# Transformer layer: differential, decayed and dilated attention, squared-ReLU feed-forward, final norm

A Trainium2 kernel in Tile, and a series of changes to it. Each change is traced through the code, then its result is given.

The kernel normalises 1024 rows and keeps the transposed result in 16 `hT` tiles as high and low F32R parts. `dense_stream` is a generator that projects queries, keys and values unit by unit through `ps_d` into `up` and `vp`. `attend_A`, `attend_B` and `attend_C` compute the attention of those units with tiles from `qp`, `pp`, `tp`, `sp` and three other PSUM pools. `paced` interleaves the two streams: each attention yield adds a `PACE` weight to `due[0]`, which is spent on dense steps, and `late` holds each `after` back by one `before`. Results pass through `mix_d` and `mxc` to the output projection, the second norm, the feed-forward loop and the final norm. The framework inserts the semaphores, and the slots of each tag go out in the order of first writes.

## The inputs

The reference program's inputs, by name, type and shape:

~~~text
x: float32 [1, 1024, 1024]
norm1_g: float32 [1, 1024]
w_in: float32 [1, 1024, 4616]
b_f: float32 [1, 8]
lam_q1: float32 [1, 32]
lam_k1: float32 [1, 32]
lam_q2: float32 [1, 32]
lam_k2: float32 [1, 32]
diff_norm_g: float32 [1, 64]
w_o: float32 [1, 1024, 1024]
norm2_g: float32 [1, 1024]
w_1: float32 [1, 1024, 4096]
w_2: float32 [1, 4096, 1024]
rel_bias: float32 [32, 16]
final_g: float32 [1024]
~~~

## The kernel

This version passes the check below.

~~~python
import math
from contextlib import ExitStack
import numpy as np
import concourse.bass as bass
import concourse.tile as tile
from concourse import bass_utils, mybir
from concourse._compat import with_exitstack
F32 = mybir.dt.float32
F32R = mybir.dt.float32r
AF = mybir.ActivationFunctionType
ALU = mybir.AluOpType
PSUM = bass.MemoryType.PSUM
DRAM = bass.MemoryType.DRAM
P = 128
S = 1024
DM = 1024
DFF = 4096
NB = 8
NEG = -1e30
EPS = 1e-6
BIG = 3e38
PACE = {"A": 0.4, "B": 0.5, "C": 1.0}
A_OFF = 0
B_OFF = 768
F_OFF = 2304
C_OFF = 2312
DILS = (1, 4, 16)
VA = 1151
VC = 383
VG3 = 127
VOFF = (VA, VA + VC, VA + 2 * VC)
VL = VA + 2 * VC + VG3
def _bucket(dist):
    d = np.maximum(dist, 0)
    df = np.maximum(d, 1).astype(np.float32)
    large = 16 + (np.log(df / np.float32(16)) / np.float32(math.log(2048 / 16))
                  * np.float32(16)).astype(np.int32)
    return np.where(d < 16, d, np.minimum(large, 31))
def _onehot():
    oh = np.zeros((33, VL), np.float32)
    def put(off, n, j, ok, dil):
        b = _bucket(j * dil)
        for i in range(n):
            oh[b[i] if ok[i] else 32, off + i] = 1.0
    j = 1023 - np.arange(VA)
    put(0, VA, j, j >= 0, 1)
    j = 255 - np.arange(VC)
    for g in range(2):
        put(VOFF[g], VC, j, (j >= 0) & (j <= 128), DILS[g])
    j = 63 - np.arange(VG3)
    put(VOFF[2], VG3, j, j >= 0, DILS[2])
    return oh
def dap(ap, offset, dims):
    return bass.AP(tensor=ap.tensor, offset=ap.offset + offset, ap=dims)
@with_exitstack
def trunk_kernel(ctx, tc, x, norm1_g, w_in, b_f, lam_q1, lam_k1, lam_q2, lam_k2,
                 diff_norm_g, w_o, norm2_g, w_1, w_2, rel_bias, final_g, onehot, out):
    nc = tc.nc
    V, G, A, T = nc.vector, nc.gpsimd, nc.scalar, nc.tensor
    dma = nc.sync.dma_start
    x = x[0]
    out = out[0]
    w_in, w_o, w_1, w_2 = w_in[0], w_o[0], w_1[0], w_2[0]
    def pool(name, bufs, space=None):
        kw = {} if space is None else dict(space=space)
        return ctx.enter_context(tc.tile_pool(name=name, bufs=bufs, **kw))
    const = pool("const", 1)
    hp = pool("hp", 16)
    up = pool("up", 10)
    pp = pool("pp", 4)
    qp = pool("qp", 8)
    wp = pool("wp", 4)
    rp = pool("rp", 2)
    vp = pool("vp", 6)
    tp = pool("tp", 4)
    sp = pool("sp", 2)
    ps_d = pool("ps_d", 2, PSUM)
    ps_s = pool("ps_s", 2, PSUM)
    ps_t = pool("ps_t", 2, PSUM)
    ps_o = pool("ps_o", 2, PSUM)
    dp = pool("dp", 1, DRAM)
    def htile(shape, dt, name):
        return hp.tile(shape, dt, tag="h", name=name)
    def utile(shape, dt, name):
        return up.tile(shape, dt, tag="u", name=name)
    def ptile(shape, dt, name):
        return pp.tile(shape, dt, tag="p", name=name)
    def qtile(shape, dt, name):
        return qp.tile(shape, dt, tag="q", name=name)
    def wtile(shape, dt, name):
        return wp.tile(shape, dt, tag="w", name=name)
    def rtile(shape, name):
        return rp.tile(shape, F32, tag="r", name=name)
    def vtile(shape, dt, name):
        return vp.tile(shape, dt, tag="v", name=name)
    def ttile(shape, name):
        return tp.tile(shape, F32, tag="t", name=name)
    def stile(shape, name, bufs=None):
        kw = {} if bufs is None else dict(bufs=bufs)
        return sp.tile(shape, F32, tag=name, name=name, **kw)
    state = {}
    ident = const.tile([P, P], F32, name="ident")
    G.memset(ident, 0.0)
    G.affine_select(out=ident, in_=ident, pattern=[[-1, P]], compare_op=ALU.not_equal,
                    fill=1.0, base=0, channel_multiplier=1)
    ident_r = const.tile([P, P], F32R, name="ident_r")
    V.tensor_copy(ident_r, ident)
    above = ttile([P, P], "above")
    G.memset(above, 0.0)
    G.affine_select(out=above, in_=above, pattern=[[-1, P]], compare_op=ALU.is_ge,
                    fill=NEG, base=0, channel_multiplier=1)
    above_r = const.tile([P, P], F32R, name="above_r")
    V.tensor_copy(above_r, above)
    def newton_rsqrt(y, t, w, eng):
        eng.tensor_tensor(w, y, y, op=ALU.mult)
        eng.tensor_tensor(w, w, t, op=ALU.mult)
        eng.tensor_scalar(w, w, -0.5, 1.5, op0=ALU.mult, op1=ALU.add)
        eng.tensor_tensor(y, y, w, op=ALU.mult)
    def row_rstd(src, junk):
        ss = stile([P, 1], "ss", 3)
        A.activation(junk, src, AF.Square, accum_out=ss)
        t = stile([P, 1], "nt", 3)
        V.tensor_scalar(t, ss, 1.0 / DM, EPS, op0=ALU.mult, op1=ALU.add)
        y = stile([P, 1], "ny", 3)
        w = stile([P, 1], "nw", 3)
        A.activation(w, t, AF.Sqrt)
        V.reciprocal(y, w)
        newton_rsqrt(y, t, w, V)
        return y
    def bcast_row(vec, n, name):
        t = ttile([P, n], name)
        dma(t, dap(vec, 0, [[0, P], [1, n]]))
        return t
    def norm_transpose(sb, src, g_bc, dst, name):
        xh = ptile([P, DM], F32, name)
        y = row_rstd(src, xh)
        V.scalar_tensor_tensor(xh, src, y, g_bc, op0=ALU.mult, op1=ALU.mult)
        half, c0 = sb // 4, (sb % 4) * P
        for q in range(2):
            pt = ps_t.tile([P, 512], F32, tag="t", name="pt")
            for k in range(4):
                kk = 4 * q + k
                T.transpose(pt[:, k * P:(k + 1) * P], xh[:, kk * P:(kk + 1) * P], ident)
            for k2 in range(2):
                src_ps = pt[:, k2 * 256:(k2 + 1) * 256].rearrange("p (k s) -> p k s", k=2)
                hi = dst[0][half][2 * q + k2][:, :, c0:c0 + P]
                lo = dst[1][half][2 * q + k2][:, :, c0:c0 + P]
                A.activation(hi, src_ps, AF.Copy)
                V.tensor_tensor(lo, src_ps, hi.bitcast(F32), op=ALU.subtract)
    def split_tiles(name):
        return [[[htile([P, 2, 512], F32R, f"{name}{l}{h}{k}") for k in range(4)]
                 for h in range(2)] for l in range(2)]
    g1_bc = bcast_row(norm1_g, DM, "g1_bc")
    hT = split_tiles("hT")
    for sb in range(NB):
        xt = vtile([P, DM], F32, "xt")
        dma(xt, x[sb * P:(sb + 1) * P, :])
        norm_transpose(sb, xt, g1_bc, hT, "xh")
    rb = const.tile([33, 16], F32, name="rb")
    G.memset(rb[32:33, :], NEG)
    nc.scalar.dma_start(rb[0:32, :], rel_bias)
    vec_d = dp.tile([16, VL], F32, name="vec_d")
    for c in range(4):
        n = min(512, VL - 512 * c)
        oh = qtile([33, 512], F32, "oh")
        nc.scalar.dma_start(oh[:, :n], onehot[:, 512 * c:512 * c + n])
        pv = ps_o.tile([P, 512], F32, tag="o", name="pv")
        T.matmul(pv[:16, :n], rb, oh[:, :n], start=True, stop=True)
        vs = qtile([16, 512], F32, "vs")
        V.tensor_copy(vs[:, :n], pv[:16, :n])
        nc.scalar.dma_start(vec_d[:, 512 * c:512 * c + n], vs[:, :n])
    rep = []
    for off, n, r0, rows in ((0, VA, 0, P), (VOFF[0], VC, 4, P), (VOFF[1], VC, 8, P),
                             (VOFF[2], VG3, 12, 64)):
        t = dp.tile([rows, 4, n], F32, name=f"rep{r0}")
        nc.scalar.dma_start(t[:, :, :], dap(vec_d[:, :], r0 * VL + off,
                                            [[0, rows], [VL, 4], [1, n]]))
        rep.append(t)
    def toeplitz(dst, r, h, n, rows, width):
        a = rep[r][:, :, :]
        nc.scalar.dma_start(dst, dap(a, h * n + rows - 1, [[4 * n - 1, rows], [1, width]]))
    lams = ttile([P, 6, 32], "lams")
    for i, v in enumerate((lam_q1, lam_k1, lam_q2, lam_k2)):
        nc.scalar.dma_start(lams[:, i, :], dap(v, 0, [[0, P], [1, 32]]))
    lam_init = 0.8 - 0.6 * math.exp(-0.3 * 0)
    ldot = const.tile([P, 2], F32, name="ldot")
    for i in range(2):
        V.tensor_tensor_reduce(out=lams[:, 4 + i, :], in0=lams[:, 2 * i, :], in1=lams[:, 2 * i + 1, :],
                               scale=1.0, scalar=0.0, op0=ALU.mult, op1=ALU.add,
                               accum_out=ldot[:, i:i + 1])
    lexp = const.tile([P, 2], F32, name="lexp")
    A.activation(lexp, ldot, AF.Exp)
    nlam = const.tile([P, 1], F32, name="nlam")
    V.tensor_tensor(nlam, lexp[:, 0:1], lexp[:, 1:2], op=ALU.subtract)
    V.tensor_scalar(nlam, nlam, lam_init, -1.0, op0=ALU.add, op1=ALU.mult)
    dg2 = const.tile([P, 1], F32, name="dg2")
    for hh in range(2):
        nc.scalar.dma_start(dg2[hh * 64:(hh + 1) * 64, :], dap(diff_norm_g, 0, [[1, 64], [1, 1]]))
    bf_bc = const.tile([P, 8], F32, name="bf_bc")
    nc.scalar.dma_start(bf_bc, dap(b_f, 0, [[0, P], [1, 8]]))
    mix_d = dp.tile([768, S], F32, name="mix_d")
    mx = [[None] * 4, [None] * 4]
    def load_split(src_rows, shape, name):
        raw = rtile(shape, "raw")
        dma(raw, src_rows)
        wh = wtile(shape, F32R, name + "h")
        wl = wtile(shape, F32R, name + "l")
        A.activation(wh, raw, AF.Copy)
        G.tensor_tensor(wl, raw, wh.bitcast(F32), op=ALU.subtract)
        return wh, wl
    def proj_T(c0, evac):
        wh, wl = load_split(w_in[:, c0:c0 + P].rearrange("(k p) n -> p k n", p=P), [P, 8, P], "wq")
        for half in range(2):
            ps = ps_d.tile([P, 512], F32, tag="d", name="psd")
            for k in range(8):
                hh = hT[0][half][k // 2][:, k % 2, :]
                hl = hT[1][half][k // 2][:, k % 2, :]
                T.matmul(ps, wh[:, k, :], hh, start=(k == 0), stop=False)
                T.matmul(ps, wh[:, k, :], hl, start=False, stop=False)
                T.matmul(ps, wl[:, k, :], hh, start=False, stop=(k == 7))
                if k % 2:
                    if k == 7:
                        evac(ps, half)
                    yield 1.3
    def proj_v(c0, nf, f_out=None):
        nv = 256 + nf
        ws = []
        for kh in range(2):
            rows = w_in[kh * 512:(kh + 1) * 512, c0:c0 + nv].rearrange("(k p) n -> p k n", p=P)
            ws.append(load_split(rows, [P, 4, nv], "wv"))
        vt = [[], []]
        per = 1 if nf else 2
        for sb in range(NB):
            half, s0 = sb // 4, (sb % 4) * P
            if sb % 4 == 0:
                for p in range(2):
                    vt[p].append(vtile([P, 4, 256], F32R, "vt"))
            if sb % per == 0:
                ps = ps_d.tile([P, 512], F32, tag="d", name="psd")
            dst = ps[:, (sb % per) * 256:(sb % per) * 256 + nv]
            for k in range(8):
                wh, wl = ws[k // 4]
                hh = hT[0][half][k // 2][:, k % 2, s0:s0 + P]
                hl = hT[1][half][k // 2][:, k % 2, s0:s0 + P]
                T.matmul(dst, hh, wh[:, k % 4, :], start=(k == 0), stop=False)
                T.matmul(dst, hh, wl[:, k % 4, :], start=False, stop=False)
                T.matmul(dst, hl, wh[:, k % 4, :], start=False, stop=(k == 7))
                if k == 3:
                    yield 1.3
            if sb % per == per - 1:
                b0 = sb % 4 - (per - 1)
                for p in range(2):
                    o = vt[p][half][:, b0:b0 + per, :].rearrange("p s (h t d) -> p s h t d", h=2, t=2)
                    i = ps[:, :per * 256].rearrange("p (s h d) -> p s h d", s=per, d=64)
                    i = i[:, :, 2 * p:2 * p + 2, :]
                    A.activation(o[:, :, :, 0, :], i, AF.Copy)
                    V.tensor_tensor(o[:, :, :, 1, :], i, o[:, :, :, 0, :].bitcast(F32),
                                    op=ALU.subtract)
                if nf:
                    V.tensor_tensor(f_out[:, sb, :], ps[:, 256:264], bf_bc, op=ALU.add)
            yield 1.3
        return vt
    def proj_A(c0, scale, dst):
        hi = utile([P, S], F32R, "ahi")
        lo = utile([P, S], F32R, "alo")
        def evac(ps, half):
            cs = slice(half * 512, (half + 1) * 512)
            A.activation(hi[:, cs], ps, AF.Copy, scale=scale)
            V.scalar_tensor_tensor(lo[:, cs], ps, scale, hi[:, cs].bitcast(F32),
                                   op0=ALU.mult, op1=ALU.subtract)
        yield from proj_T(c0, evac)
        dma(dst[0], hi.bitcast(F32))
        dma(dst[1], lo.bitcast(F32))
    def stack_A(src, u, swap):
        st = utile([P, S], F32R, "sa")
        base = 32 * u * S
        for r in range(2):
            dims = [[0, 2], [S, 32], [1, S]] if not swap else [[P * S, 2], [S, 32], [1, S]]
            dma(st[64 * r:64 * r + 64, :].bitcast(F32),
                dap(src, base + (0 if swap else r * P * S), dims))
        return st
    def permuted(ps_rows, dst_rows, half, dil):
        if dil == 1:
            return ps_rows, dst_rows[:, half * 512:(half + 1) * 512]
        nj = 512 // dil
        i = ps_rows.rearrange("p (j r) -> p r j", r=dil)
        o = dst_rows.rearrange("p (r j) -> p r j", r=dil)[:, :, half * nj:(half + 1) * nj]
        return i, o
    def stack_q(c0, dil):
        qs = [utile([P, S], F32R, "qs") for _ in range(2)]
        def evac(ps, half):
            for hh in range(2):
                own, oth = slice(hh * 64, hh * 64 + 64), slice(64 - hh * 64, 128 - hh * 64)
                i, o = permuted(ps[own, :], qs[hh][own, :], half, dil)
                A.activation(o, i, AF.Copy, scale=0.125)
                i, o2 = permuted(ps[own, :], qs[hh][oth, :], half, dil)
                V.scalar_tensor_tensor(o2, i, 0.125, o.bitcast(F32), op0=ALU.mult, op1=ALU.subtract)
        yield from proj_T(c0, evac)
        return qs
    def stack_k(c0, dil):
        kh = [utile([P, S], F32R, "kh") for _ in range(2)]
        kl = utile([P, S], F32R, "kl")
        def evac(ps, half):
            for hh in range(2):
                own = slice(hh * 64, hh * 64 + 64)
                i, o = permuted(ps[own, :], kh[hh][own, :], half, dil)
                A.activation(o, i, AF.Copy)
                i, o2 = permuted(ps[own, :], kl[own, :], half, dil)
                V.tensor_tensor(o2, i, o.bitcast(F32), op=ALU.subtract)
        yield from proj_T(c0, evac)
        for hh, t in enumerate(kh):
            own, oth = slice(hh * 64, hh * 64 + 64), slice(64 - hh * 64, 128 - hh * 64)
            dma(t[oth, :].bitcast(F32), t[own, :].bitcast(F32))
        return kh, kl
    def qk_mats(qs, kh, kl, hh, cols):
        own = slice(hh * 64, hh * 64 + 64)
        return [(qs[hh][:, cols], kh[hh]), (qs[hh][own, cols], kl[own, :])]
    def transposed(blocks):
        n = P * len(blocks)
        pt = ps_t.tile([P, 512], F32, tag="t", name="pt")
        for i, b in enumerate(blocks):
            T.transpose(pt[:, i * P:(i + 1) * P], b, ident)
        hi = qtile([P, 512], F32R, "pTh")
        lo = qtile([P, 512], F32R, "pTl")
        A.activation(hi[:, :n], pt[:, :n], AF.Copy)
        V.tensor_tensor(lo[:, :n], pt[:, :n], hi[:, :n].bitcast(F32), op=ALU.subtract)
        return hi, lo
    def prow(wq):
        return qtile([P, 512], F32, "prow") if wq <= 512 else ptile([P, S], F32, "prow")
    def out_sum(po, n, dst, view=lambda a: a):
        u = stile([64, 256], "u", 2)
        A.activation(u[:, :n], po[64:128, :n], AF.Copy)
        V.tensor_tensor(dst, view(po[0:64, :n]), view(u[:, :n]), op=ALU.add)
    def pv_block(po, cols, vt, kb, h, pT, c0, n, first, last):
        lhs = vt[kb // 4][:, kb % 4, h * P:(h + 1) * P]
        for part in range(2):
            T.matmul(po[:, cols:cols + n], lhs, pT[part][:, c0:c0 + n],
                     start=(first and part == 0), stop=(last and part == 1))
    def causal_pv(ip, rows, vt, h, dst):
        po = ps_o.tile([P, 512], F32, tag="o", name="po")
        def turn(m):
            k0, k1 = 2 * m * P, (2 * m + 1) * P
            blocks = [rows[0][:, k0:k0 + P], rows[1][:, k0:k0 + P]]
            if m < ip:
                blocks.append(rows[0][:, k1:k1 + P])
            blocks.append(rows[1][:, k1:k1 + P])
            return transposed(blocks)
        nxt = turn(0)
        yield
        for m in range(ip + 1):
            pT = nxt
            if m < ip:
                nxt = turn(m + 1)
                yield
            pv_block(po, 0, vt, 2 * m, h, pT, 0, 256, m == 0, False)
            if m == ip:
                pv_block(po, P, vt, 2 * m + 1, h, pT, 256, P, False, True)
            else:
                pv_block(po, 0, vt, 2 * m + 1, h, pT, 256, 256, False, False)
        out_sum(po, 256, dst)
        yield
    def softmax_row(pt, mats, table, wq, acc, mask=False):
        for ch in range((wq + 511) // 512):
            n = min(512, wq - 512 * ch)
            s = ps_s.tile([P, 512], F32, tag="s", name="s")
            diag = mask and 512 * ch + n == wq
            for i, (q, k) in enumerate(mats):
                T.matmul(s[:, :n], q, k[:, 512 * ch:512 * ch + n],
                         start=(i == 0), stop=(not diag and i == len(mats) - 1))
            if diag:
                T.matmul(s[:, n - P:n], ident_r, above_r, start=False, stop=True)
            V.tensor_tensor_reduce(out=pt[:, 512 * ch:512 * ch + n], in0=s[:, :n],
                                   in1=table[:, 512 * ch:512 * ch + n], scale=-1.0,
                                   scalar=BIG if ch == 0 else acc[:, ch - 1:ch],
                                   op0=ALU.add, op1=ALU.min, accum_out=acc[:, ch:ch + 1])
            yield
        nch = (wq + 511) // 512
        A.activation(pt[:, :wq], pt[:, :wq], AF.Exp, bias=acc[:, nch - 1:nch], scale=-1.0,
                     accum_out=acc[:, 2:3])
    half_ones = const.tile([P, P], F32, name="half_ones")
    G.memset(half_ones, 0.0)
    for hh in range(2):
        G.memset(half_ones[hh * 64:(hh + 1) * 64, hh * 64:(hh + 1) * 64], 1.0 / 64)
    aqk_d = dp.tile([2, 2, 2, P, S], F32, name="aqk_d")
    def project_A(p):
        yield from proj_A(A_OFF + p * P, 32 ** -0.5, aqk_d[0, p])
        yield from proj_A(A_OFF + 256 + p * P, 1.0, aqk_d[1, p])
    def stacks_A(h):
        return [[stack_A(aqk_d[i, h // 2], 2 * (h % 2) + c, i == 1) for c in range(2)]
                for i in range(2)]
    def attend_A(h, qk, vt):
        qs, ks = qk
        p, hh = h // 2, h % 2
        box = {}
        def before(ip):
            if ip == 0:
                if hh == 0:
                    state["oa", p] = ttile([P, S], "oa")
                box["tab"] = ttile([P, S], "tab")
                toeplitz(box["tab"], 0, h, VA, P, S)
            rows = []
            for qi in (2 * ip, 2 * ip + 1):
                wq = (qi + 1) * P
                acc = stile([P, 2, 3], "acc", 6)
                ps = []
                for c in range(2):
                    pt = prow(wq)
                    yield from softmax_row(pt, [(qs[c][:, qi * P:(qi + 1) * P], ks[c])],
                                           box["tab"][:, 896 - P * qi:], wq, acc[:, c, :])
                    ps.append(pt)
                r = stile([P, 2], "rec", 6)
                V.reciprocal(r, acc[:, :, 2])
                V.tensor_tensor(r[:, 1:2], r[:, 1:2], nlam, op=ALU.mult)
                G.tensor_scalar(ps[1][:, :wq], ps[1][:, :wq], r[:, 1:2], 1.0,
                                op0=ALU.mult, op1=ALU.mult)
                V.scalar_tensor_tensor(ps[0][:, :wq], ps[0][:, :wq], r[:, 0:1], ps[1][:, :wq],
                                       op0=ALU.mult, op1=ALU.add)
                rows.append(ps[0])
            return rows
        def after(ip, rows):
            oa = state["oa", p]
            yield from causal_pv(ip, rows, vt[p], hh,
                                 oa[hh * 64:(hh + 1) * 64, ip * 256:(ip + 1) * 256])
            if ip == 3 and hh == 1:
                norm_A(p, oa)
        for ip in range(4):
            yield (lambda ip=ip: before(ip)), (lambda rows, ip=ip: after(ip, rows))
    def norm_A(p, oa):
        t = ptile([P, S], F32, "nat")
        y = ptile([P, S], F32, "nay")
        w = ptile([P, S], F32, "naw")
        G.tensor_tensor(w, oa, oa, op=ALU.mult)
        for half in range(2):
            cs = slice(half * 512, (half + 1) * 512)
            pm = ps_s.tile([P, 512], F32, tag="s", name="s")
            T.matmul(pm, half_ones, w[:, cs], start=True, stop=True)
            V.tensor_scalar(t[:, cs], pm, EPS, None, op0=ALU.add)
        A.activation(y, t, AF.Ln)
        A.activation(y, y, AF.Exp, scale=-0.5)
        G.tensor_tensor(w, y, y, op=ALU.mult)
        V.tensor_tensor(w, w, t, op=ALU.mult)
        V.tensor_scalar(w, w, -0.5, 1.5, op0=ALU.mult, op1=ALU.add)
        G.tensor_tensor(y, y, w, op=ALU.mult)
        V.tensor_tensor(oa, oa, y, op=ALU.mult)
        V.tensor_scalar(oa, oa, dg2, 1.0 - lam_init, op0=ALU.mult, op1=ALU.mult)
        dma(mix_d[p * P:(p + 1) * P, :], oa)
    oc_d = dp.tile([3, 2, P, S], F32, name="oc_d")
    st_d = dp.tile([3, 2, 4, S], F32, name="st_d")
    co_d = dp.tile([3, 4, S], F32, name="co_d")
    def project_C(g, p):
        qs = yield from stack_q(C_OFF + g * 256 + p * P, DILS[g])
        kh, kl = yield from stack_k(C_OFF + 768 + g * 256 + p * P, DILS[g])
        return qs, kh, kl
    def values_C(g):
        vn = yield from proj_v(C_OFF + 1536 + g * 256, 0)
        if g == 0:
            return vn
        vt = []
        for p in range(2):
            v_d = dp.tile([S, 256], F32, name=f"v_d{g}{p}")
            for half in range(2):
                dma(v_d[half * 512:(half + 1) * 512, :].rearrange("(s p) n -> p s n", p=P),
                    vn[p][half].bitcast(F32))
            vt.append(v_d)
        return vt
    def reload_C(g, v_d):
        vt = []
        for u in range(2):
            t = vtile([P, 4, 256], F32R, "vp")
            if g == 1:
                for r in range(2):
                    dma(t[:, 2 * r:2 * r + 2, :].bitcast(F32),
                        dap(v_d[:, :], (2 * u + r) * 256, [[4 * 256, P], [512 * 256, 2], [1, 256]]))
            else:
                for c in range(2):
                    dma(t[c * 64:(c + 1) * 64].bitcast(F32),
                        dap(v_d[:, :], (8 * u + c) * 256, [[16 * 256, 64], [2 * 256, 4], [1, 256]]))
            vt.append(t)
        return vt
    def attend_C(g, p, qk, vt):
        qs, kh, kl = qk
        box = {}
        def setup():
            box["oc"] = ttile([P, S], "oc")
            box["st"] = stile([P, 2, 2, NB], "st", 2)
            tab = box["tab"] = ttile([P, 2, 256], "tabc")
            for hh in range(2):
                h = 2 * p + hh
                if g < 2:
                    toeplitz(tab[:, hh, :], 1 + g, h, VC, P, 256)
                else:
                    for c in range(2):
                        G.memset(tab[c * 64:(c + 1) * 64, hh, (1 - c) * 64:(2 - c) * 64], NEG)
                        toeplitz(tab[c * 64:(c + 1) * 64, hh, c * 64:(c + 1) * 64], 3, h, VG3, 64, 64)
        def block(s, qi, k0, nk, hh):
            for i, (q, k) in enumerate(qk_mats(qs, kh, kl, hh, slice(qi * P, (qi + 1) * P))):
                T.matmul(s, q, k[:, k0:k0 + nk], start=(i == 0), stop=(i == 1))
        def soft(s, pt, qi, nk, t0, hh):
            st = box["st"]
            nm = st[:, 0, hh, qi:qi + 1]
            V.tensor_tensor_reduce(out=pt, in0=s, in1=box["tab"][:, hh, t0:t0 + nk], scale=-1.0,
                                   scalar=BIG, op0=ALU.add, op1=ALU.min, accum_out=nm)
            A.activation(pt, pt, AF.Exp, bias=nm, scale=-1.0, accum_out=st[:, 1, hh, qi:qi + 1])
        def before(hh, ip):
            if hh == 0 and ip == 0:
                setup()
            if g < 2:
                pt = qtile([P, 2, 256], F32, "prow")
                s = ps_s.tile([P, 512], F32, tag="s", name="s")
                spec = []
                for j in range(2):
                    qi = 2 * ip + j
                    nk = 256 if (j == 1 or (g == 0 and ip > 0)) else P
                    spec.append((qi, j, nk, (qi + 1) * P - nk, 256 - nk))
                for qi, j, nk, k0, t0 in spec:
                    block(s[:, j * 256 + t0:(j + 1) * 256], qi, k0, nk, hh)
                for qi, j, nk, k0, t0 in spec:
                    soft(s[:, j * 256 + t0:(j + 1) * 256], pt[:, j, t0:], qi, nk, t0, hh)
            else:
                pt = qtile([P, 4, P], F32, "prow")
                s = ps_s.tile([P, 512], F32, tag="s", name="s")
                for j in range(4):
                    block(s[:, j * P:(j + 1) * P], 4 * ip + j, (4 * ip + j) * P, P, hh)
                for j in range(4):
                    soft(s[:, j * P:(j + 1) * P], pt[:, j, :], 4 * ip + j, P, 0, hh)
            yield
            return pt
        def after(hh, ip, pt):
            orow = box["oc"][hh * 64:(hh + 1) * 64, :]
            if g < 2:
                prev = g == 0 and ip > 0
                p0, p1 = pt[:, 0, :], pt[:, 1, :]
                blocks = [p0[:, P:256], p1[:, 0:P], p1[:, P:256]]
                if prev:
                    blocks.append(p0[:, 0:P])
                pT = transposed(blocks)
                yield
                po = ps_o.tile([P, 512], F32, tag="o", name="po")
                pv_block(po, 0, vt, 2 * ip, hh, pT, 0, 256, True, False)
                pv_block(po, P, vt, 2 * ip + 1, hh, pT, 256, P, False, not prev)
                if prev:
                    pv_block(po, 0, vt, 2 * ip - 1, hh, pT, 384, P, False, True)
                if g == 0:
                    dst = orow[:, ip * 256:(ip + 1) * 256]
                else:
                    dst = orow.rearrange("p (j r) -> p r j", r=4)[:, ip, :]
                out_sum(po, 256, dst)
            else:
                pT = transposed([pt[:, j, :] for j in range(4)])
                yield
                po = ps_o.tile([P, 512], F32, tag="o", name="po")
                for j in range(4):
                    pv_block(po, j * P, vt, 4 * ip + j, hh, pT, j * P, P, True, True)
                for v in range(2):
                    c0 = 8 * ip + 4 * v
                    dst = orow.rearrange("p (j r) -> p r j", r=16)[:, c0:c0 + 4, :]
                    out_sum(po[:, v * 256:(v + 1) * 256], 256, dst,
                            lambda a: a.rearrange("p (r j) -> p r j", j=64))
            yield
            if hh == 1 and ip == n_ip - 1:
                store_C(g, p, box["oc"], box["st"])
                if g == 2:
                    combine_C(p)
        n_ip = 4 if g < 2 else 2
        for hh in range(2):
            for ip in range(n_ip):
                yield ((lambda hh=hh, ip=ip: before(hh, ip)),
                       (lambda pt, hh=hh, ip=ip: after(hh, ip, pt)))
    def store_C(g, p, oc, st):
        dma(oc_d[g, p], oc)
        pst = ps_t.tile([P, 512], F32, tag="t", name="pt")
        T.transpose(pst[:32, :P], st.rearrange("p t h b -> p (t h b)"), ident)
        sr = stile([32, P], "sr", 1)
        A.activation(sr, pst[:32, :P], AF.Copy)
        for t in range(2):
            dma(st_d[g, t, 2 * p:2 * p + 2, :].rearrange("h (b q) -> (h b) q", q=P),
                sr[16 * t:16 * t + 16, :])
    def combine_C(p):
        cm = qtile([16, 4, 128], F32, "cm")
        cs = qtile([16, 4, 128], F32, "cs")
        ce = qtile([16, 4, 128], F32, "ce")
        nat = [[None] * 3 for _ in range(2)]
        for g in range(3):
            for t, tile_ in ((0, cm), (1, cs)):
                d = tile_[:, g, :]
                dl = DILS[g]
                nj = 128 // dl
                for hd in range(2):
                    base = st_d[g, t, 2 * p + hd:2 * p + hd + 1, :]
                    if g == 0:
                        dma(d[8 * hd:8 * hd + 8, :], dap(base, 0, [[128, 8], [1, 128]]))
                    else:
                        dma(d[8 * hd:8 * hd + 8, :].rearrange("p (r j) -> p r j", r=dl),
                            dap(base, 0, [[nj, 8], [S // dl, dl], [1, nj]]))
                if g == 0:
                    nat[t][g] = d.rearrange("p (j r) -> p j r", r=4)
                else:
                    nat[t][g] = d.rearrange("p (r j) -> p j r", r=dl)
        def view(g, a):
            return a.rearrange("p (j r) -> p j r", r=(4, 4, 16)[g])
        nmin, tot, tmp = cm[:, 3, :], cs[:, 3, :], ce[:, 3, :]
        V.tensor_tensor(view(1, nmin), nat[0][0], nat[0][1], op=ALU.min)
        V.tensor_tensor(view(2, nmin), view(2, nmin), nat[0][2], op=ALU.min)
        for g in range(3):
            e = ce[:, g, :]
            V.tensor_tensor(view(g, e), nat[0][g], view(g, nmin), op=ALU.subtract)
            A.activation(e, e, AF.Exp, scale=-1.0)
            if g == 0:
                V.tensor_tensor(view(g, tot), view(g, e), nat[1][g], op=ALU.mult)
            else:
                V.tensor_tensor(view(g, tmp), view(g, e), nat[1][g], op=ALU.mult)
                V.tensor_tensor(tot, tot, tmp, op=ALU.add)
        V.reciprocal(tmp, tot)
        for g in range(3):
            V.tensor_tensor(ce[:, g, :], ce[:, g, :], tmp, op=ALU.mult)
            dma(co_d[g, 2 * p:2 * p + 2].rearrange("h (q n) -> (h q) n", n=128), ce[:, g, :])
        acc = None
        for g in range(3):
            oc = ttile([P, S], "oc2")
            dma(oc, oc_d[g, p])
            cb = ttile([P, S], "cb")
            for hh in range(2):
                dma(cb[hh * 64:(hh + 1) * 64, :],
                    dap(co_d[g, 2 * p + hh], 0, [[0, 64], [1, S]]))
            if g == 0:
                V.tensor_tensor(oc, oc, cb, op=ALU.mult)
                acc = oc
            else:
                G.tensor_tensor(oc, oc, cb, op=ALU.mult)
                V.tensor_tensor(acc, acc, oc, op=ALU.add)
        for half in range(2):
            if p == 0:
                mx[half][3] = tuple(htile([P, 2, 512], F32R, "mxc") for _ in range(2))
            hi, lo = (t[:, p, :] for t in mx[half][3])
            src = acc[:, half * 512:(half + 1) * 512]
            A.activation(hi, src, AF.Copy)
            V.tensor_tensor(lo, src, hi.bitcast(F32), op=ALU.subtract)
    cum = const.tile([P, NB, 8], F32, name="cum")
    ncum_d = dp.tile([64, P], F32, name="ncum_d")
    def decay_B(fl):
        f = fl.rearrange("p b h -> p (b h)")
        lx = qtile([P, 512], F32, "lx")
        t = [lx[:, 64 * i:64 * (i + 1)] for i in range(4)]
        V.scalar_tensor_tensor(t[0], f, -1.0, f, op0=ALU.mult, op1=ALU.max)
        A.activation(t[0], t[0], AF.Exp, scale=-1.0)
        V.tensor_scalar(t[1], t[0], 1.0, None, op0=ALU.add)
        V.tensor_scalar(t[2], t[1], -1.0, None, op0=ALU.add)
        V.tensor_tensor(t[2], t[0], t[2], op=ALU.subtract)
        V.reciprocal(t[3], t[1])
        V.tensor_tensor(t[2], t[2], t[3], op=ALU.mult)
        A.activation(t[1], t[1], AF.Ln)
        V.tensor_tensor(t[1], t[1], t[2], op=ALU.add)
        V.scalar_tensor_tensor(t[0], f, 0.0, t[1], op0=ALU.min, op1=ALU.subtract)
        lf = t[0].rearrange("p (b h) -> p b h", h=8)
        pre = t[3].rearrange("p (b h) -> p b h", h=8)
        V.memset(pre[:, 0, :], 0.0)
        for b in range(1, NB):
            V.tensor_tensor(pre[:, b, :], pre[:, b - 1, :], lf[:, b - 1, :], op=ALU.add)
        tri = lx[:, 256:512].rearrange("p (t q) -> p t q", t=2)
        G.memset(tri, 1.0)
        G.affine_select(out=tri[:, 0, :], in_=tri[:, 0, :], pattern=[[1, P]], compare_op=ALU.is_ge,
                        fill=0.0, base=0, channel_multiplier=-1)
        pc = ps_o.tile([P, 512], F32, tag="o", name="po")
        T.matmul(pc[:, :64], tri[:, 0, :], t[0], start=True, stop=False)
        T.matmul(pc[:, :64], tri[:, 1, :], t[3], start=False, stop=True)
        V.tensor_copy(cum.rearrange("p b h -> p (b h)"), pc[:, :64])
        pt = ps_t.tile([P, 512], F32, tag="t", name="pt")
        T.transpose(pt[:64, :P], cum.rearrange("p b h -> p (b h)"), ident)
        nr = qtile([64, P], F32, "nr")
        A.activation(nr, pt[:64, :P], AF.Copy, scale=-1.0)
        dma(ncum_d[:, :], nr)
    def project_B(p):
        qs = yield from stack_q(B_OFF + p * P, 1)
        kh, kl = yield from stack_k(B_OFF + 512 + p * P, 1)
        return qs, kh, kl
    def attend_B(p, qk, vt):
        qs, kh, kl = qk
        box = {}
        def before(hh, ip):
            h = 2 * p + hh
            if ip == 0:
                if hh == 0:
                    box["ob"] = ttile([P, S], "ob")
                nck = box["nck"] = ttile([P, S], "nck")
                dma(nck.rearrange("p (b q) -> p b q", q=P),
                    dap(ncum_d[:, :], h * P, [[0, P], [8 * P, NB], [1, P]]))
            nck = box["nck"]
            rows = []
            wd, c0 = (2 * ip + 2) * P, 2 * ip * P
            dec = ttile([P, S], "dec")
            ref = stile([P, 1], "ref", 3)
            V.tensor_scalar(ref, nck[:, c0:c0 + 1], -1.0, None, op0=ALU.mult)
            G.tensor_scalar(dec[:, :wd], nck[:, :wd], ref, 1.0, op0=ALU.add, op1=ALU.mult)
            for qi in (2 * ip, 2 * ip + 1):
                wq = (qi + 1) * P
                acc = stile([P, 3], "accb", 6)
                pt = prow(wq)
                yield from softmax_row(pt, qk_mats(qs, kh, kl, hh, slice(qi * P, (qi + 1) * P)),
                                       dec, wq, acc, mask=True)
                r = stile([P, 1], "recb", 6)
                V.reciprocal(r, acc[:, 2:3])
                G.tensor_scalar(pt[:, :wq], pt[:, :wq], r, 1.0, op0=ALU.mult, op1=ALU.mult)
                rows.append(pt)
            return rows
        def after(hh, ip, rows):
            h, ob = 2 * p + hh, box["ob"]
            orow = ob[hh * 64:(hh + 1) * 64, :]
            yield from causal_pv(ip, rows, vt[p % 2], hh, orow[:, ip * 256:(ip + 1) * 256])
            if ip == 3:
                dma(mix_d[256 + h * 64:256 + (h + 1) * 64, :], orow)
        for hh in range(2):
            for ip in range(4):
                yield ((lambda hh=hh, ip=ip: before(hh, ip)),
                       (lambda rows, hh=hh, ip=ip: after(hh, ip, rows)))
    def wo_tiles(m):
        raw = rtile([P, DM], "raw")
        dma(raw, w_o[m * P:(m + 1) * P, :])
        wh = utile([P, DM], F32R, "woh")
        A.activation(wh, raw, AF.Copy)
        wl = (ptile if m < 4 else wtile if m < 6 else utile)([P, DM], F32R, "wol")
        G.tensor_tensor(wl, raw, wh.bitcast(F32), op=ALU.subtract)
        return wh, wl
    wo = [None] * 8
    def mixed(half, mp):
        raw = htile([P, 2, 512], F32, "mxr")
        dma(raw, mix_d[2 * mp * P:(2 * mp + 2) * P, half * 512:(half + 1) * 512]
            .rearrange("(m p) s -> p m s", p=P))
        hi = htile([P, 2, 512], F32R, "mxh")
        lo = htile([P, 2, 512], F32R, "mxl")
        A.activation(hi, raw, AF.Copy)
        V.tensor_tensor(lo, raw, hi.bitcast(F32), op=ALU.subtract)
        mx[half][mp] = (hi, lo)
    xa = []
    def out_proj(sb, ms):
        half, s0 = sb // 4, (sb % 4) * P
        for dh in range(2):
            cs = slice(dh * 512, (dh + 1) * 512)
            ps = ps_d.tile([P, 512], F32, tag="d", name="psd")
            for m in ms:
                hi, lo = mx[half][m // 2]
                hi, lo = hi[:, m % 2, s0:s0 + P], lo[:, m % 2, s0:s0 + P]
                T.matmul(ps, hi, wo[m][0][:, cs], start=(m == ms[0]), stop=False)
                T.matmul(ps, hi, wo[m][1][:, cs], start=False, stop=False)
                T.matmul(ps, lo, wo[m][0][:, cs], start=False, stop=(m == ms[-1]))
            V.tensor_tensor(xa[sb][:, cs], xa[sb][:, cs], ps, op=ALU.add)
            yield 0.65 * len(ms)
    def out_proj_early(sbs):
        for sb in sbs:
            xt = vtile([P, DM], F32, "xa") if sb < 6 else ttile([P, DM], "xa")
            dma(xt, x[sb * P:(sb + 1) * P, :])
            xa.append(xt)
            yield from out_proj(sb, range(6))
    sched = [("A", 0, h) for h in range(4)]
    sched += [("B", 0, p) for p in (2, 3, 0, 1)]
    sched += [("C", g, p) for g in range(3) for p in range(2)]
    def prepare(u):
        kind, g, p = u
        if kind == "A":
            if p == 0:
                state["va"] = yield from proj_v(A_OFF + 512, 0)
                yield from project_A(0)
            qk = stacks_A(p)
            if p == 1:
                yield from project_A(1)
            return qk, state["va"]
        if kind == "C":
            if p == 0:
                state["v"] = yield from values_C(g)
            qk = yield from project_C(g, p)
            v = state["v"][p]
            return qk, (v if g == 0 else reload_C(g, v))
        if p == 2:
            fl = stile([P, NB, 8], "fl", 1)
            state["v"] = yield from proj_v(B_OFF + 1024 + 256, 8, fl)
            state["fl"] = fl
        if p == 0:
            state["v"] = yield from proj_v(B_OFF + 1024, 0)
        v = state["v"]
        return (yield from project_B(p)), v
    def tasks():
        for i, (kind, g, p) in enumerate(sched):
            while len(ready) <= i:
                next(dense)
            if kind == "A":
                gen = attend_A(p, *ready[i])
            elif kind == "B":
                gen = attend_B(p, *ready[i])
            else:
                gen = attend_C(g, p, *ready[i])
            for j, (before, after) in enumerate(gen):
                if (kind, p, j) == ("A", 3, 2):
                    while "fl" not in state:
                        next(dense)
                    decay_B(state["fl"])
                if (kind, g, p) == ("C", 1, 0):
                    state["mixed"] = True
                yield PACE[kind], before, after
    ready = []
    due = [0.0]
    def dense_stream():
        for u in sched:
            ready.append((yield from prepare(u)))
        while "mixed" not in state:
            yield None
        for m in range(6):
            wo[m] = wo_tiles(m)
        for half in range(2):
            for mp in range(3):
                mixed(half, mp)
        yield from out_proj_early(range(6))
    def paced(gen, w):
        while True:
            try:
                next(gen)
            except StopIteration as e:
                return e.value
            due[0] += w
            while due[0] > 0:
                d = next(dense, None)
                if d is None:
                    due[0] = 0.0
                else:
                    due[0] -= d
    dense = dense_stream()
    late = None
    for w, before, after in tasks():
        val = paced(before(), w)
        if late is not None:
            paced(late[1], late[0])
        late = (w, after(val))
    paced(late[1], late[0])
    for _ in dense:
        pass
    h2 = [[None, None], [None, None]]
    for _ in out_proj_early((6, 7)):
        pass
    for m in (6, 7):
        wo[m] = wo_tiles(m)
    g2_bc = bcast_row(norm2_g, DM, "g2_bc")
    for sb in range(NB):
        for _ in out_proj(sb, (6, 7)):
            pass
        half = sb // 4
        if sb % 4 == 3:
            for l in range(2):
                h2[l][half] = [htile([P, 2, 512], F32R, f"h2{l}{half}{k}") for k in range(4)]
            for b in range(sb - 3, sb + 1):
                norm_transpose(b, xa[b], g2_bc, h2, "xh")
    NF = 4
    NCH = DFF // (NF * P)
    gf_bc = bcast_row(final_g, DM, "gf_bc")
    for c in range(NCH):
        us = []
        for f in range(NF):
            ft = c * NF + f
            wh, wl = load_split(w_1[:, ft * P:(ft + 1) * P].rearrange("(k p) n -> p k n", p=P),
                                [P, 8, P], "w1")
            uh = utile([P, S], F32R, "uh")
            ul = utile([P, S], F32R, "ul")
            tmp = utile([P, S], F32, "ut")
            for half in range(2):
                cs = slice(half * 512, (half + 1) * 512)
                ps = ps_d.tile([P, 512], F32, tag="d", name="psd")
                for k in range(8):
                    hh = h2[0][half][k // 2][:, k % 2, :]
                    hl = h2[1][half][k // 2][:, k % 2, :]
                    T.matmul(ps, wh[:, k, :], hh, start=(k == 0), stop=False)
                    T.matmul(ps, wh[:, k, :], hl, start=False, stop=False)
                    T.matmul(ps, wl[:, k, :], hh, start=False, stop=(k == 7))
                A.activation(tmp[:, cs], ps, AF.Relu)
                V.tensor_tensor(tmp[:, cs], tmp[:, cs], tmp[:, cs], op=ALU.mult)
                A.activation(uh[:, cs], tmp[:, cs], AF.Copy)
                V.tensor_tensor(ul[:, cs], tmp[:, cs], uh[:, cs].bitcast(F32), op=ALU.subtract)
            us.append((uh, ul))
        w2s = []
        for f in range(NF):
            ft = c * NF + f
            raw = rtile([P, DM], "raw")
            dma(raw, w_2[ft * P:(ft + 1) * P, :])
            if f < 2:
                hl = [ptile([P, DM], F32R, "w2") for _ in range(2)]
                hl = [[t[:, :512], t[:, 512:]] for t in hl]
            else:
                hl = [[qtile([P, 512], F32R, "w2")[:, :] for _ in range(2)] for _ in range(2)]
            for dh in range(2):
                cs = slice(dh * 512, (dh + 1) * 512)
                A.activation(hl[0][dh], raw[:, cs], AF.Copy)
                G.tensor_tensor(hl[1][dh], raw[:, cs], hl[0][dh].bitcast(F32), op=ALU.subtract)
            w2s.append(hl)
        for sb in range(NB):
            ss = slice(sb * P, (sb + 1) * P)
            for dh in range(2):
                cs = slice(dh * 512, (dh + 1) * 512)
                ps = ps_d.tile([P, 512], F32, tag="d", name="psd")
                for f in range(NF):
                    T.matmul(ps, us[f][0][:, ss], w2s[f][0][dh], start=(f == 0), stop=False)
                    T.matmul(ps, us[f][0][:, ss], w2s[f][1][dh], start=False, stop=False)
                    T.matmul(ps, us[f][1][:, ss], w2s[f][0][dh], start=False, stop=(f == NF - 1))
                V.tensor_tensor(xa[sb][:, cs], xa[sb][:, cs], ps, op=ALU.add)
            if c == NCH - 1:
                y = row_rstd(xa[sb], wtile([P, DM], F32, "junk"))
                V.scalar_tensor_tensor(xa[sb], xa[sb], y, gf_bc, op0=ALU.mult, op1=ALU.mult)
                dma(out[ss, :], xa[sb])
_INS = ['x', 'norm1_g', 'w_in', 'b_f', 'lam_q1', 'lam_k1', 'lam_q2', 'lam_k2', 'diff_norm_g',
        'w_o', 'norm2_g', 'w_1', 'w_2', 'rel_bias', 'final_g']
_OUTS = [((1, 1024, 1024), 'float32')]
def kernel(**inputs):
    import numpy as _np
    import concourse.bacc as _bacc
    import concourse.tile as _tile
    from concourse import mybir as _mybir
    from concourse.bass_utils import run_bass_kernel_spmd as _run
    nc = _bacc.Bacc("TRN2", target_bir_lowering=False, num_devices=1)
    arrays, args = {}, []
    for name in _INS + ['onehot']:
        a = _onehot() if name == 'onehot' else _np.ascontiguousarray(inputs[name])
        arrays[f"in_{name}_dram"] = a
        args.append(nc.dram_tensor(f"in_{name}_dram", a.shape, _mybir.dt.from_np(a.dtype), kind="ExternalInput").ap())
    for i, (shape, dtype) in enumerate(_OUTS):
        dt = _mybir.dt.from_np(_np.dtype(dtype))
        args.append(nc.dram_tensor(f"out_{i}_dram", shape, dt, kind="ExternalOutput").ap())
    with _tile.TileContext(nc) as tc:
        trunk_kernel(tc, *args)
    r = _run(nc, [arrays], core_ids=[0])
    got = tuple(r.results[0][f"out_{i}_dram"] for i in range(len(_OUTS)))
    return got[0]
~~~

## The check

Each version is built for the chip and then run in the instruction-level simulator with its race detector on. The run must end, and the outputs must be finite and agree with the reference within bounds. A version can fail by a data race (a PSUM bank conflict among them), a semaphore race, a deadlock, NaN or inf, wrong values, a read of memory that it has not written, or a refusal by the build. The simulator fills memory that was never written with NaN and refuses most reads of bytes that still belong to an earlier tile. Tile gives a tile its slot at its first write; tiles of one tag take their slots in the order in which the code first writes them, while other ready work may be reordered; a deadlock over slots is found when the kernel is built.

## Change 1, to the kernel above

~~~diff
--- before.py
+++ after.py
@@ -19,7 +19,7 @@
 NEG = -1e30
 EPS = 1e-6
 BIG = 3e38
-PACE = {"A": 0.4, "B": 0.5, "C": 1.0}
+PACE = {"A": 0.5, "B": 0.7, "C": 2.0}
 A_OFF = 0
 B_OFF = 768
 F_OFF = 2304
~~~

The change raises the three `PACE` weights, so `paced` draws more work from `dense` for each step of attention. Two things are to be checked: whether every `up` and `vp` tile that `dense_stream` first writes gets a slot freed by attention work that does not wait behind it, and whether `mixed` is still traced after every store to the `mix_d` rows it reads.

`up` has 10 slots: heads 0 and 1 hold eight `sa` tiles, which leaves two for an `ahi`, `alo` pair, and two adjoining B or C units need five each. `vp` has 6: four value tiles of a pair beside two that the preceding unit still reads. `attend_A`, `attend_B` and `attend_C` take their own tiles from `qp`, `pp`, `tp`, `sp`, `ps_s`, `ps_t` and `ps_o`, and `combine_C` adds `mxc` tiles from `hp`, traced after `mixed`. So the attention that a unit's `up` or `vp` tile waits on is that of earlier units. `lx` waits on `fl`, hence on `vt[0]` of A, but `decay_B` is fixed at `("A", 3, 2)`, after head 1's last read. `woh` and `xa` follow and wait on C units.

`mixed` stands behind `while "mixed" not in state`; the flag is set at the first step of `("C", 1, 0)`. `late` then holds an `after` of C, so `norm_A`'s stores to rows 0 to 255 and `attend_B`'s to rows 256 to 767 are already traced. A stream that arrives earlier yields `None`, which sets `due[0]` to 0.

Verdict: it passes the check.

Result: the version passed the check.

## Change 2, on top of change 1

~~~diff
--- before.py
+++ after.py
@@ -838,8 +838,7 @@
         wo[m] = wo_tiles(m)
     g2_bc = bcast_row(norm2_g, DM, "g2_bc")
     for sb in range(NB):
-        for _ in out_proj(sb, (6, 7)):
-            pass
+        out_proj(sb, (6, 7))
         half = sb // 4
         if sb % 4 == 3:
             for l in range(2):
~~~

The change replaces the loop that iterated over `out_proj(sb, (6, 7))` with a plain call of it. Two things are to be checked: whether `xa[sb]` holds the contribution of `wo[6]` and `wo[7]` before `norm_transpose` reads it, and whether the tiles of `wo` and `mx` free their slots before the `h2` and feed-forward tiles of the same tags need them.

`out_proj` contains `yield 0.65 * len(ms)`, so it is a generator function. The bare line `out_proj(sb, (6, 7))` builds a generator object and traces none of its body. For all eight `sb` the matmuls of `mx[half][3]` with `wo[6]` and `wo[7]` are lost, and with them the add into `xa[sb]`. `xa[sb]` then holds `x` plus the sum over `range(6)` that `out_proj_early` made. `mx[half][3]` is the `mxc` pair, the dilated C heads, which meet rows 768 to 1023 of `w_o`. `norm_transpose(b, xa[b], g2_bc, h2, "xh")` reads `xa` without them.

The slots do come free. `wo[6]` and `wo[7]` take four `up` tiles whose last access is now their own split. The other `wo` tiles and the 12 `mxh` and `mxl` tiles end with `out_proj_early((6, 7))` at the latest, and `mxc` ends in `combine_C`. The 16 `h2` tiles and the `uh` tiles get their slots, and the kernel runs to its end.

Every value is finite, but a quarter of the mixed width is missing from the residual.

Verdict: it gives wrong values.

Result: the version gave wrong values.

~~~text
output 0 (1, 1024, 1024): relative error 3.816e-01 (under 2e-2 is asked for); farthest at (0, 196, 670): -0.9443234205245972 for 5.655792713165283
~~~

## Change 3, to the kernel above

~~~diff
--- before.py
+++ after.py
@@ -19,6 +19,7 @@
 NEG = -1e30
 EPS = 1e-6
 BIG = 3e38
+ORDER = "A00 A01 A02 A03 B02 B03 B00 B01 C00 C01 C10 C11 C20 C21"
 PACE = {"A": 0.4, "B": 0.5, "C": 1.0}
 A_OFF = 0
 B_OFF = 768
@@ -429,6 +430,10 @@
         t = ptile([P, S], F32, "nat")
         y = ptile([P, S], F32, "nay")
         w = ptile([P, S], F32, "naw")
+        half_ones = qtile([P, P], F32, "half_ones")
+        G.memset(half_ones, 0.0)
+        for hh in range(2):
+            G.memset(half_ones[hh * 64:(hh + 1) * 64, hh * 64:(hh + 1) * 64], 1.0 / 64)
         G.tensor_tensor(w, oa, oa, op=ALU.mult)
         for half in range(2):
             cs = slice(half * 512, (half + 1) * 512)
@@ -639,7 +644,7 @@
     ncum_d = dp.tile([64, P], F32, name="ncum_d")
     def decay_B(fl):
         f = fl.rearrange("p b h -> p (b h)")
-        lx = qtile([P, 512], F32, "lx")
+        lx = stile([P, 512], "lx", 1)
         t = [lx[:, 64 * i:64 * (i + 1)] for i in range(4)]
         V.scalar_tensor_tensor(t[0], f, -1.0, f, op0=ALU.mult, op1=ALU.max)
         A.activation(t[0], t[0], AF.Exp, scale=-1.0)
@@ -660,13 +665,14 @@
         G.memset(tri, 1.0)
         G.affine_select(out=tri[:, 0, :], in_=tri[:, 0, :], pattern=[[1, P]], compare_op=ALU.is_ge,
                         fill=0.0, base=0, channel_multiplier=-1)
-        pc = ps_o.tile([P, 512], F32, tag="o", name="po")
+        yield
+        pc = ps_d.tile([P, 512], F32, tag="d", name="psd")
         T.matmul(pc[:, :64], tri[:, 0, :], t[0], start=True, stop=False)
         T.matmul(pc[:, :64], tri[:, 1, :], t[3], start=False, stop=True)
         V.tensor_copy(cum.rearrange("p b h -> p (b h)"), pc[:, :64])
-        pt = ps_t.tile([P, 512], F32, tag="t", name="pt")
+        pt = ps_d.tile([P, 512], F32, tag="d", name="psd")
         T.transpose(pt[:64, :P], cum.rearrange("p b h -> p (b h)"), ident)
-        nr = qtile([64, P], F32, "nr")
+        nr = stile([64, P], "nr", 1)
         A.activation(nr, pt[:64, :P], AF.Copy, scale=-1.0)
         dma(ncum_d[:, :], nr)
     def project_B(p):
@@ -750,9 +756,7 @@
             dma(xt, x[sb * P:(sb + 1) * P, :])
             xa.append(xt)
             yield from out_proj(sb, range(6))
-    sched = [("A", 0, h) for h in range(4)]
-    sched += [("B", 0, p) for p in (2, 3, 0, 1)]
-    sched += [("C", g, p) for g in range(3) for p in range(2)]
+    sched = [(k[0], int(k[1]), int(k[2])) for k in ORDER.split()]
     def prepare(u):
         kind, g, p = u
         if kind == "A":
@@ -765,18 +769,21 @@
             return qk, state["va"]
         if kind == "C":
             if p == 0:
-                state["v"] = yield from values_C(g)
+                state["C", g] = yield from values_C(g)
             qk = yield from project_C(g, p)
-            v = state["v"][p]
+            v = state["C", g][p]
             return qk, (v if g == 0 else reload_C(g, v))
+        if p % 2 == 0:
+            fl = stile([P, NB, 8], "fl", 1) if p else None
+            state["B", p // 2] = yield from proj_v(B_OFF + 1024 + 256 * (p // 2), 8 if p else 0, fl)
+            if p:
+                chain = decay_B(fl)
+                next(chain)
+        qk = yield from project_B(p)
         if p == 2:
-            fl = stile([P, NB, 8], "fl", 1)
-            state["v"] = yield from proj_v(B_OFF + 1024 + 256, 8, fl)
-            state["fl"] = fl
-        if p == 0:
-            state["v"] = yield from proj_v(B_OFF + 1024, 0)
-        v = state["v"]
-        return (yield from project_B(p)), v
+            for _ in chain:
+                pass
+        return qk, state["B", p // 2]
     def tasks():
         for i, (kind, g, p) in enumerate(sched):
             while len(ready) <= i:
@@ -787,12 +794,8 @@
                 gen = attend_B(p, *ready[i])
             else:
                 gen = attend_C(g, p, *ready[i])
-            for j, (before, after) in enumerate(gen):
-                if (kind, p, j) == ("A", 3, 2):
-                    while "fl" not in state:
-                        next(dense)
-                    decay_B(state["fl"])
-                if (kind, g, p) == ("C", 1, 0):
+            for before, after in gen:
+                if (kind, g, p) == ("C", 2, 0):
                     state["mixed"] = True
                 yield PACE[kind], before, after
     ready = []
~~~

The change reads `sched` from `ORDER`, keys values by group, builds `half_ones` inside `norm_A`, runs `decay_B` as a two-part generator in `prepare` on `sp` and `ps_d` tiles, and sets `mixed` later. Two things are to be checked: whether `decay_B` has written `ncum_d` before `attend_B` reads it, and whether `half_ones` gets a `qp` slot without waiting on work behind it.

`attend_B` for `B02`, the first B unit in `ORDER`, needs an entry in `ready` that `prepare` returns only after `for _ in chain:`, so `dma(ncum_d[:, :], nr)` is traced before the load of `nck`. `half_ones` is written and last read inside one `norm_A` call. The `before` traced ahead of it keeps two row tiles in the 8 slots of `qp`, so a slot is there.

The size of `sp` decides. Its tags, padded to 32 bytes, come to 384 (`ss`, `nt`, `ny`, `nw`) + 2048 (`u`) + 768 (`acc`, `rec`, `accb`, `recb`) + 256 (`st`) + 512 (`sr`) + 256 (`fl`) + 96 (`ref`) = 4320 bytes per partition. `stile([P, 512], "lx", 1)` adds 2048 and `stile([64, P], "nr", 1)` adds 512, giving 6880.

The pools opened earlier take 2528 (`const`), 65536 (`hp`), 40960 (`up`), 16384 each (`pp`, `qp`, `tp`), 16896 (`wp`), 8448 (`rp`) and 24576 (`vp`): 208096. The Trainium skill's page "SBUF — State Buffer" gives about 208 KiB usable, 212992 bytes, so at most some 4900 remain and `sp` cannot be placed.

Verdict: the build refuses it.

Result: the version was refused by the build.

~~~text
ValueError: Not enough space for pool "sp" with 6.71875 kb per partition, max_allocated=0 in MemoryType.SB. There was 4.625 kb per partition left
  Pool allocated at kernel.py:67
  line 926, in kernel: trunk_kernel(tc, *args)
~~~

## Change 4, on top of change 1

~~~diff
--- before.py
+++ after.py
@@ -660,7 +660,7 @@
         G.memset(tri, 1.0)
         G.affine_select(out=tri[:, 0, :], in_=tri[:, 0, :], pattern=[[1, P]], compare_op=ALU.is_ge,
                         fill=0.0, base=0, channel_multiplier=-1)
-        pc = ps_o.tile([P, 512], F32, tag="o", name="po")
+        pc = ps_d.tile([P, 512], F32, tag="d", name="psd")
         T.matmul(pc[:, :64], tri[:, 0, :], t[0], start=True, stop=False)
         T.matmul(pc[:, :64], tri[:, 1, :], t[3], start=False, stop=True)
         V.tensor_copy(cum.rearrange("p b h -> p (b h)"), pc[:, :64])
~~~

The change takes `pc` in `decay_B` from `ps_d` instead of `ps_o`, with the raised `PACE` in force. Two things are to be checked: whether the `psd` tiles written before `pc` can be evacuated into `up` without attention work whose `qp` tiles follow `nr`, and whether a `psd` sum that `dense` has left open stays intact while `pc` uses the pool.

Head 0's 33 yields at 0.5 buy 13 dense steps of 1.3 and leave `due[0]` at -0.4; to start head 1, `tasks` pulls `dense` to the first yield of B's `proj_v`. Ninety-one more yields precede `decay_B` at `("A", 3, 2)`: 45.5 - 0.4 buys 35 steps. Fifteen end `proj_v`, 16 run `project_B(2)`, and four run half 0 of `stack_q` in `project_B(3)`, with its `evac`.

Head 3's `sa` tiles hold four of the 10 `up` slots. With head 2's scores all traced, the rest are released: five go to `project_B(2)`, one to the next `qs[0]`. `qs[1]` waits for head 3, some of whose reads of its `sa` tiles are traced after `nr`, so that one `psd` may keep its `ps_d` slot. The `psd` before it drains into `kh` and `kl`, which have slots, and `pc` takes its place.

The `psd` that remains was closed by `stop=(k == 7)`. Each tile is a whole 2 KiB bank, and by the Trainium skill's page "PSUM — Partial Sum Buffer" `pc`'s `start=True` clears written bits in its own bank alone. The unread sum stays.

Verdict: it passes the check.

Result: the version passed the check.

## Change 5, to the kernel above

~~~diff
--- before.py
+++ after.py
@@ -639,7 +639,7 @@
     ncum_d = dp.tile([64, P], F32, name="ncum_d")
     def decay_B(fl):
         f = fl.rearrange("p b h -> p (b h)")
-        lx = qtile([P, 512], F32, "lx")
+        lx = rtile([P, 1024], "lx")
         t = [lx[:, 64 * i:64 * (i + 1)] for i in range(4)]
         V.scalar_tensor_tensor(t[0], f, -1.0, f, op0=ALU.mult, op1=ALU.max)
         A.activation(t[0], t[0], AF.Exp, scale=-1.0)
~~~

The change takes `lx` in `decay_B` from `rp`, as a 1024-column tile under the tag of `raw`, instead of from `qp`. Two things are to be checked: whether the `raw` tiles ahead of `lx` in `rp` are released without waiting on work behind `lx` or `nr`, and whether every column of `lx` that is read has been written first.

`decay_B` is traced at `("A", 3, 2)`. By then 91 yields at 0.4, less 1.1 overdrawn by head 0, have bought 28 steps of 1.3 past the first yield of B's `proj_v`, which stops `dense` in `stack_k` of `project_B(2)`. The last `raw` tiles ahead of `lx` are that unit's two. Each is read by `A.activation(wh, raw, AF.Copy)` and the `G.tensor_tensor` after it. Their outputs take the 4 `wp` slots that `wvh` and `wvl` of `proj_v` leave. `proj_v` finishes once `vt[0]` of A is released, and head 1's last read of it is traced before `lx`. So the two `rp` slots clear from work in front, and 4096 bytes of `lx` fit a slot sized by `[P, 4, 264]`, 4224 bytes.

`t[0]` to `t[3]` cover columns 0 to 255. `t[0]` is written from `f`, `t[1]` from `t[0]`, `t[2]` and `t[3]` from `t[1]`; `pre` then rewrites `t[3]` block by block from its `V.memset`. `G.memset(tri, 1.0)` fills columns 256 to 511 before the matmuls read them. All accesses lie in these 512 columns.

Verdict: it passes the check.

Result: the version passed the check.
